# A change to a kernel

A Trainium2 kernel in raw Bass. Each change is traced through the code before it is run; then its result is given, and at the end why.

## The inputs

From the reference program:

~~~python
D_MODEL = 1024
BATCH = 1
SEQ = 256
DEPTH = 2
PLE_DIM = 256
N_EVEN = (DEPTH + 1) // 2
N_ODD = DEPTH // 2
DA_HEADS = 4
DA_HEAD_DIM = 64
DA_V_DIM = 2 * DA_HEAD_DIM
DA_QK_WIDTH = DA_HEADS * 2 * DA_HEAD_DIM
DA_WIDTH = DA_HEADS * DA_V_DIM
ROPE_THETA = 500000.0
ROT_DIM = DA_HEAD_DIM // 4
Q_BLOCK = 128
SC_WIDTH = 512
SC_WIDTH_CONV = 3
EVEN_IN_WIDTH = 3 * DA_QK_WIDTH // 2 * 2 // 2 * 0 + DA_QK_WIDTH * 2 + DA_WIDTH + 3 * SC_WIDTH
GM_WIDTH = D_MODEL
GM_GROUPS = 8
GM_GROUP_CH = GM_WIDTH // GM_GROUPS
GM_CHUNK = 128
D_FF = 2816
N_EXPERTS = 8
TOP_K = 2
MOE_BLOCK = 256
RMS_EPS = 1e-6
LN_EPS = 1e-5
HEAD_DIM = 64
D_MIX = D_MODEL
N_MIXERS = 4
N_GROUP_HEADS = D_MIX // (N_MIXERS * HEAD_DIM)
QB = 128
NEG = -1e30
TINY = 1e-30
BIG = 1e9
SWA_HEADS = N_GROUP_HEADS
SWA_KV_HEADS = 2
SWA_WINDOW = 128
MLA_HEADS = N_GROUP_HEADS
MLA_Q_RANK = 3 * D_MODEL // 16
MLA_KV_RANK = D_MODEL // 8
MLA_NOPE = 64
MLA_ROPE = 32
MLA_V = 64
ROPE_THETA_2 = 10000.0
NSA_CMP_LEN = 32
def setup_inputs(seed=0):
    out = dict(first_inputs(seed))
    for name, value in second_inputs(seed + 1).items():
        if name != "x":
            out[name + "_2"] = value
    return out
def setup_inputs(seed=0):
    import zlib
    import numpy as np
    out = dict(_drawn_inputs(seed))
    spreads = {}
    factors = {'ln_ple': 3.44,
     'c_ln_b': 4.944,
     'norm_mix_g_2': 8.0,
     'norm_mlp_g_2': 4.542,
     'b_ada_2': 2.674,
     'swa_sinks_2': 28.112,
     'mla_q_norm_g_2': 8.0,
     'mla_kv_norm_g_2': 8.0,
     'nsa_cmp_pos_k_2': 8.0,
     'nsa_cmp_pos_v_2': 31.15,
     'nsa_cmp_k_w1_2': 4.334,
     'nsa_cmp_k_w2_2': 4.198,
     'final_norm_g_2': 8.293}
    for name, (base, spread) in spreads.items():
        noise = np.random.default_rng([zlib.crc32(name.encode()), seed]).standard_normal(out[name].shape)
        drawn = base * np.exp(spread * noise) if base else spread * noise
        out[name] = jnp.asarray(drawn.astype(out[name].dtype))
    for name, factor in factors.items():
        out[name] = (out[name] * factor).astype(out[name].dtype)
    return out
~~~

## The kernel

This version passes the check below. Parts that the changes do not touch are left out, as marked.

~~~python
import math
from contextlib import ExitStack
import numpy as np
import concourse.bass as bass
from concourse import mybir
F32 = mybir.dt.float32
F32R = mybir.dt.float32r
I32 = mybir.dt.int32
U32 = mybir.dt.uint32
ALU = mybir.AluOpType
ACT = mybir.ActivationFunctionType
AX = mybir.AxisListType
P = 128
D = 1024
S = 256
KT = D // P
QB = S // P
BANK = 512
# ... lines 19 to 21 left out
PAIRS = 3
MOE_PAIRS = 4
F1 = 2816
NE = 8
# ... lines 26 to 52 left out
W_CIN = W_PLE0 + 5
W_COUT = W_CIN + 8
# ... lines 55 to 88 left out
def buffers_of_halves():
    moe = range(2 * W_MOE, 2 * W_PLE1)
    buffer = [(m - moe.start) % MOE_PAIRS if m in moe else m % PAIRS for m in range(2 * SLOTS)]
    held, before = {}, []
    for m, b in enumerate(buffer):
        before.append(held.get(b, -1))
        held[b] = m
    return buffer, before
# ... lines 97 to 117 left out
for _n, _w in [("gain", 80), ("subln", 1), ("conv", 12), ("invf", 1), ("bs", 8), ("router", 64),
               ("iota", 8), ("c", 8), ("bada", 64), ("mlag", 6), ("pos", 64), ("nsac", 2 * NCMP), ("ident", P),
               ("qscale", 6), ("cmpw2", 2 * 192), ("before", P), ("slot", 2 * P), ("rot0", P), ("rotm", P), ("cosm", S), ("sinm", S),
               ("alibi", 2 * S), ("causal", 2 * S), ("window", 2 * S), ("ple", 4 * S)]:
    COLS[_n] = (_at, _at + _w)
    _at += _w
# ... lines 124 to 130 stand in the diff
SCALED_AT = {k: 3 * i for i, k in enumerate(k for k in range(10) if k not in RAW)}
ROOTS_AT = {2: 5, 3: 7, 5: 12}
NORMS = ["mix0", "ffn0", "ple0", "mix1", "ffn1", "ple1", "b0mix", "b0mlp", "b1mix", "b1mlp"]
def attention_groups(block_layer):
    if block_layer is None:
# ... lines 136 to 149 left out
def build(nc, a, out):
    stream, consts, pos, c_in_row, lam_in, ln_rows, w_s, sinks, bada_rows, fin_row, x_in = (
        a[n] for n in ("stream", "consts", "pos", "c", "lam", "ln_rows", "w_s", "sinks", "bada_rows", "fin_row", "x"))
    with ExitStack() as ctx:
        def sb(name, shape, dt=F32):
            return ctx.enter_context(nc.sbuf_tensor(name, shape, dt))
        def sem(name):
            return ctx.enter_context(nc.semaphore(name))
        ps = ctx.enter_context(nc.psum_tensor("ps", [P, 8, BANK], F32))
        ring = sb("ring", [P, RING, SLOT])
        w_hi = sb("w_hi", [P, PAIRS, HALF], F32R)
        w_lo = sb("w_lo", [P, PAIRS, HALF], F32R)
        x_hi = sb("x_hi", [P, KT, S], F32R)
        x_lo = sb("x_lo", [P, KT, S], F32R)
        h_hi = sb("h_hi", [P, 2, BANK], F32R)
        h_lo = sb("h_lo", [P, 2, BANK], F32R)
        resid = sb("resid", [P, QB, D])
        xT = sb("xT", [P, KT, S])
# ... lines 168 to 172 left out
        ones = sb("ones", [P, P])
        stat = sb("stat", [P, 16])
# ... lines 175 to 189 left out
        top = sb("top", [P, QB, 8])
        topi = sb("topi", [P, QB, 8], U32)
        route = sb("route", [P, QB, 4, 8])
        logit = sb("logit", [P, QB, 8])
        member = sb("member", [P, QB, NE])
        place = sb("place", [P, QB, NE + 1])
# ... lines 196 to 200 left out
        most = sb("most", [P, 8])
# ... lines 202 to 206 left out
        def col(name, a=0, n=None):
            lo, hi = COLS[name]
            return con[:, lo + a:(lo + a + n if n is not None else hi)]
        ident = col("ident")
# ... lines 211 to 216 left out
        v_rows = arena[:, 2048:4096].rearrange("p (b n) -> p b n", b=QB)
# ... lines 218 to 249 left out
        y_hi = nc.alloc_sbuf_tensor_at("y_hi", [P, D], F32R, offset=top_at)
        y_lo = nc.alloc_sbuf_tensor_at("y_lo", [P, D], F32R, offset=top_at + 4 * D)
        y_slots = nc.alloc_sbuf_tensor_at("y_slots", [P, D], F32, offset=top_at)
        x_store = nc.dram_tensor("x_store", (NE * P, D), F32, kind="Internal").ap()
        y_store = nc.dram_tensor("y_store", ((NE - 1) * P, D), F32, kind="Internal").ap()
        pickT = h_hi[:, 0, 256:512]
        probT = nc.alloc_sbuf_tensor_at("probT", [P, 2, 8, P], F32, offset=top_at)
        scratch = xT[:, :, :].rearrange("p k s -> p (k s)")
        blk = scratch[:, 1024:1536].rearrange("p (v l n) -> p v l n", v=2, n=16)
        def half_buffer(m):
            b = BUFFER[m]
            return (w_hi[:, b, :], w_lo[:, b, :]) if b < PAIRS else (w_hi3[:, :], w_lo3[:, :])
        def bank(b, n=1):
# ... lines 263 to 276 left out
        consts_made = sem("consts_made")
        root_asked = sem("root_asked")
        root_ready = sem("root_ready")
        rows_scaled = sem("rows_scaled")
        rowsT_ready = sem("rowsT_ready")
# ... lines 282 to 287 stand in the diff
        out_ready = sem("out_ready")
        squared = sem("squared")
        normed = sem("normed")
        projT_kept = sem("projT_kept")
        vrows_kept = sem("vrows_kept")
# ... lines 293 to 318 left out
        resid_ready = sem("resid_ready")
# ... lines 320 to 328 left out
        logits_ready = sem("logits_ready")
        route_asked = sem("route_asked")
        route_exp = sem("route_exp")
# ... lines 332 to 384 left out
        dve_step = sem("dve_step")
# ... lines 386 to 400 left out
        def bc(ap, n):
            return ap.unsqueeze(2).broadcast_to([ap.shape[0], ap.shape[1], n])
# ... lines 403 to 406 left out
        def _(sp):
            sp.dma_start(resid[:, :, :], x_in.rearrange("(b p) n -> p b n", p=P)).then_inc(resid_in, 16)
# ... lines 409 to 429 left out
        def _(pe):
# ... lines 431 to 437 left out
            unsplit = [None]
            def keep_warm(n, b):
                for _ in range(n):
                    pe.matmul(ps[:, b, :], x_hi[:, 6, 0:P], x_lo[:, 4:6, :].rearrange("p a s -> p (a s)"),
                              start=True, stop=True)
            def rowsT(k):
                def turn(t, f):
                    at = ps[:, 4 + f // 2, (f % 2) * S + t * P:(f % 2) * S + (t + 1) * P]
                    c = slice(f * P, (f + 1) * P)
                    return pe.transpose(at, (resid if k == 6 or k in RAW else rows)[:, t, c], ident)
                def scaled(n):
                    if k in RAW:
# ... lines 450 to 456 stand in the diff
                    turn(0, f)
                scaled(2)
                for f in range(KT):
                    if f == 4:
                        if k in RAW:
                            scaled(3)
                        for late in range(4, KT):
                            turn(0, late)
                        if k not in RAW:
                            scaled(3)
# ... lines 467 to 474 stand in the diff
                    if k == KT - 1:
                        unsplit[0] = None
            def feature_tile(m, b, i):
                w = half_slot(m, KT)
                for k in range(KT):
                    x_tile(k)
                    last = product(ps[:, b, i * S:(i + 1) * S], [v[:, k, :] for v in w],
                                   (x_hi[:, k, :], x_lo[:, k, :]), k == 0, k == KT - 1)
# ... lines 483 to 496 left out
            def row_part(w, t, lhs, b0, start, stop):
                for h in range(2):
                    row_end[0] = product(ps[:, b0 + 2 * t + h, :], [v[:, t * P:(t + 1) * P] for v in lhs],
                                            [v[:, 0, h * BANK:(h + 1) * BANK] for v in w], start, stop)
# ... lines 501 to 717 left out
            def gated_transposes(t):
                pe.wait_ge(gated, t + 1)
                for half in range(2):
                    for i in range(4):
                        f = 4 * half + i
                        last = pe.transpose(ps[:, 2 * t + half, i * P:(i + 1) * P], rows[:, t, f * P:(f + 1) * P], ident)
                    last.then_inc(catT_ready, 1)
            u0, c0 = 2 * (W_CIN + 4), 2 * W_COUT
# ... lines 726 to 729 left out
            for t in range(QB):
                for k in range(5, KT):
                    if t == 0:
                        w.append(half_slot(u0 + k, 1))
                    if (t, k) == (1, KT - 1):
                        gated_transposes(0)
                    row_part(w[k - 5], t, (x_hi[:, k, :], x_lo[:, k, :]), 4, False, k == KT - 1)
# ... lines 737 to 749 left out
                    if (t, k) == (0, 2):
                        gated_transposes(1)
                    row_part(w[k], t, (x_hi[:, k, :], x_lo[:, k, :]), 4, k == 0, False)
                    if t == 1:
                        row_end[0].then_inc(half_done, 1)
# ... lines 755 to 775 stand in the diff
                for half_ in range(2):
                    for i in range(4):
                        f = 4 * half_ + i
                        for t in range(QB):
                            last = pe.matmul(ps[:, 6 + half_, i * P:(i + 1) * P], rows[:, t, f * P:(f + 1) * P],
                                             sel[:, t, :], start=t == 0, stop=t == 1)
                    last.then_inc(w.gather_ready, 1)
            def turn_slots(e):
                pe.wait_ge(x_slots_in, 16 * e)
                for half_ in range(2):
                    for i in range(4):
                        f = 4 * half_ + i
                        last = pe.transpose(ps[:, 6 + half_, i * P:(i + 1) * P], x_slots[:, f * P:(f + 1) * P], ident)
                    last.then_inc(moe.gather_ready, 1)
            def moe_up(m, k0, s, c0):
                w = half_slot(m, 2)
                for i in range(2):
                    k = k0 + i
                    last = product(ps[:, s % 2, :], [v[:, k, c0:c0 + P] for v in (x_hi, x_lo)],
                                   [v[:, i, :] for v in w], k == 0, k == KT - 1)
                last.then_inc(half_done, 1)
            def moe_turn(s):
                pe.wait_ge(moe.hid_ready, s + 1)
                for i in range(2):
                    c = 256 * (s % 2) + i * P
                    last = pe.transpose(ps[:, 2, c:c + P], hid_rows[:, s % 2, i * P:(i + 1) * P], ident)
# ... lines 802 to 1107 left out
        def _(dve):
            steps = [0]
            def link(ins):
                steps[0] += 1
                ins.then_inc(dve_step, 1)
                dve.wait_ge(dve_step, steps[0])
# ... lines 1114 to 1136 left out
            def split_to(m_end):
                for m in range(split_at[0], min(m_end, split_end[0])):
                    if m % 2 == 0:
                        for slot in ada_before(m // 2):
                            fold(slot)
                    dve.wait_ge(hi_ready, m + 1)
                    a = m % 2 * HALF
                    hi, lo = half_buffer(m)
                    q = PLACE["work", m // 2]
                    dve.tensor_tensor(lo, ring[:, q % RING, a:a + HALF], hi.bitcast(F32), ALU.subtract)\
                        .then_inc(lo_ready, 1)
                    split_at[0] = m + 1
# ... lines 1149 to 1155 left out
            def root(src, n, scale, eps):
                dve.tensor_scalar(stat[:, 0:n], src, scale, eps, ALU.mult, ALU.add).then_inc(root_asked, 1)
                roots[0] += 1
                dve.wait_ge(root_ready, roots[0])
# ... lines 1160 to 1162 left out
            def ask_root(k, t):
                if k == 6:
                    sum_of_squares(6, 2 * t + 2)
                    m, q = stat[:, 2 * t:2 * t + 1], stat[:, 2 * t + 1:2 * t + 2]
                    dve.tensor_scalar(m, stat[:, 8 + 2 * t:9 + 2 * t], 1.0 / D, RMS_EPS, ALU.mult, ALU.add)
                    link(dve.tensor_scalar(q, stat[:, 9 + 2 * t:10 + 2 * t], 1.0 / D, None, ALU.mult))
                    ins = dve.scalar_tensor_tensor(out=q, in0=m, scalar=RMS_EPS, in1=q, op0=ALU.mult, op1=ALU.add)
                elif t == 0:
                    if SQUARES[k] == 2:
                        link(dve.tensor_tensor_reduce(out=rows[:, 0, :], in0=resid[:, 0, :], in1=resid[:, 0, :],
                                                      scale=1.0, scalar=0.0, op0=ALU.mult, op1=ALU.add,
                                                      accum_out=stat[:, 8:9]))
                    else:
                        sum_of_squares(k, 1)
                    ins = dve.tensor_scalar(stat[:, 0:1], stat[:, 8:9], 1.0 / D, RMS_EPS, ALU.mult, ALU.add)
                else:
                    sum_of_squares(k, SQUARES[k] - 1)
                    link(dve.tensor_scalar(stat[:, 1:2], stat[:, 9:10], 1.0 / D, RMS_EPS, ALU.mult, ALU.add))
                    sum_of_squares(k, SQUARES[k])
                    ins = dve.scalar_tensor_tensor(out=stat[:, 1:2], in0=stat[:, 10:11], scalar=1.0 / D,
                                                   in1=stat[:, 1:2], op0=ALU.mult, op1=ALU.add)
                ins.then_inc(root_asked, 1)
                roots[0] += 1
                asked[t] = roots[0]
            asked = [0, 0]
            def scale(k, t):
                dve.wait_ge(root_ready, asked[t])
                if k == 10:
                    dve.scalar_tensor_tensor(out=rows[:, t, :], in0=resid[:, t, :], scalar=stat[:, t:t + 1],
                                             in1=ln_g, op0=ALU.mult, op1=ALU.mult).then_inc(out_ready, 1)
                else:
                    r = stat[:, 2 * t + 1:2 * t + 2] if k == 6 else stat[:, t:t + 1]
                    src, dst = (rows, resid) if k == 6 else (resid, rows)
                    if k == 4:
                        dve.wait_ge(moe_gain_in, 16)
                        for c in (slice(0, BANK), slice(BANK, D)):
                            ins = dve.scalar_tensor_tensor(out=rows[:, t, c], in0=resid[:, t, c], scalar=r,
                                                           in1=moe_gain[:, c], op0=ALU.mult, op1=ALU.mult)
                            if (t, c.start) != (0, 0):
                                ins.then_inc(rows_scaled, 1)
                        return
                    for c in [slice(0, D)] if t == 0 else [slice(0, BANK), slice(BANK, D)]:
                        dve.tensor_scalar(dst[:, t, c], src[:, t, c], r, None, ALU.mult).then_inc(rows_scaled, 1)
            def norm(k, gain, shift=None, next_half=None, before=None, between=None, early=False):
                if not early and k not in RAW:
                    ask_root(k, 1)
                if before is not None:
                    before()
                if next_half is not None:
                    split_to(next_half)
                if k not in RAW:
                    scale(k, 1)
                if next_half is not None:
# ... lines 1216 to 1227 stand in the diff
                                      shift[:, f:f + 1], ALU.mult, ALU.add).then_inc(gained, 1)
                turns = {0: (0, 1), 2: (4,), 3: (5,)} if shift is not None else {}
                for f in range(KT):
                    for ahead_ in turns.get(f, ()):
                        modulate(ahead_)
                    dve.wait_ge(normed_hi, KT * NORM_AT[k] + (f + 1 if shift is not None else f // 2 * 2 + 2))
                    hi = x_hi[:, f, :].bitcast(F32)
                    if shift is not None:
                        if f in OWN_TILES:
                            dve.wait_ge(gained, GAINED_AT[k] + OWN_TILES.index(f) + 1)
                        else:
                            dve.wait_ge(modulated, 4 * (k - 6) + ACT_TILES.index(f) + 1)
                        ins = dve.tensor_tensor(x_lo[:, f, :], xT[:, f, :], hi, ALU.subtract)
                    else:
                        ins = dve.scalar_tensor_tensor(out=x_lo[:, f, :], in0=ps[:, 4 + f // 2, (f % 2) * S:(f % 2 + 1) * S],
                                                       scalar=gain[:, f:f + 1], in1=hi, op0=ALU.mult, op1=ALU.subtract)
                    ins.then_inc(normed, 1)
            def gain(k):
                return col("gain", 8 * k, 8)
            branches = [0]
            def add_branch(k, end, gate=None, first_half=0, b0=4):
                split_to(2 * end)
                branches[0] += 1
                for t in range(QB):
# ... lines 1252 to 1256 left out
                    if gate is not None:
                        link(dve.tensor_tensor(rows[:, t, :], src, gate, ALU.mult))
                        src = rows[:, t, :]
                    soon = gate is None or first_half
                    if t == 0:
# ... lines 1262 to 1275 stand in the diff
                ask_root(k, 1)
            def attention_parts(layer):
                groups = attention_groups(layer)
                base = GROUP_BASE[0 if layer is None else layer + 1]
                def soften(i):
# ... lines 1281 to 1293 left out
                    if kind in ("diff", "mla"):
                        table = col("causal", qb * S, kw)
                    else:
                        table = {"swa": col("window", qb * S, kw), "nsac": col("nsac", qb * NCMP, NCMP)}\
                            .get(kind, col("alibi", qb * S, kw))
                    for u in range(4):
                        o = head_of(kind, u)
                        slope = SLOPES[{"swa": 0, "moba": 2}.get(kind, 1) + 3 * o]
                        scale = {"mla": 96.0 ** -0.5, "diff": 0.125}.get(kind, slope)
# ... lines 1303 to 1375 left out
            def keep_gated(t):
                for half in range(2):
                    dve.wait_ge(catT_hi, 2 + 2 * t + half + 1)
                    at = slice(None), slice(4 * half, 4 * half + 4), slice(t * P, (t + 1) * P)
                    dve.tensor_tensor(x_lo[at], ps[:, 2 * t + half, :].rearrange("p (f s) -> p f s", f=4),
                                      x_hi[at].bitcast(F32), ALU.subtract).then_inc(catT_kept, 1)
            def keep_cat(count, before, gain=None):
                for n in range(count):
                    dve.wait_ge(catT_hi, before + n + 1)
# ... lines 1385 to 1394 left out
            def first_heads(before):
                for t in range(QB):
                    dve.wait_ge(catT_hi, before + t + 1)
                    hi, lo = (v.rearrange("p (a b) s -> p a b s", b=2)[:, 0:4:3, :, t * P:(t + 1) * P]
                              for v in (x_hi, x_lo))
                    dve.tensor_tensor(lo, ps[:, t, :].rearrange("p (a b s) -> p a b s", a=2, b=2), hi.bitcast(F32),
                                      ALU.subtract).then_inc(catT_kept, 1)
            def two_heads(f0, b, before):
                dve.wait_ge(catT_hi, before + 1)
                hi, lo = (v[:, f0:f0 + 2, :].rearrange("p f (t s) -> p t f s", t=2) for v in (x_hi, x_lo))
                dve.tensor_tensor(lo, ps[:, b, :].rearrange("p (t f s) -> p t f s", t=2, f=2), hi.bitcast(F32),
                                  ALU.subtract).then_inc(catT_kept, 1)
# ... lines 1407 to 1411 left out
            def scale_columns(l, i):
                dve.wait_ge(ada_taken, 2 * l + i + 1)
                dve.scalar_tensor_tensor(out=modg[:, i, :], in0=ada[:, 16 * i + 8:16 * i + 16], scalar=1.0,
                                         in1=gain(6 + 2 * l + i), op0=ALU.add, op1=ALU.mult).then_inc(modg_ready, 1)
                dve.wait_ge(modg_ready, 2 * l + i + 1)
            dve.memset(ones[:, :], 1.0).then_inc(consts_made, 1)
# ... lines 1418 to 1515 left out
            dve.tensor_scalar(stat[:, 0:8], stat[:, 8:16], 1.0 / P, RMS_EPS, ALU.mult, ALU.add).then_inc(root_asked, 1)
            roots[0] += 1
            split_to(reach(2 * (W_BCH + 4) + 1))
            dve.wait_ge(root_ready, roots[0])
# ... lines 1520 to 1538 left out
            def split_ple(layer):
                split(h_hi[:, 0, :], h_lo[:, 0, :], col("ple", 2 * S * layer, 2 * S)).then_inc(ple_split, 1)
# ... lines 1541 to 1544 left out
            def ple(layer, k, last=None):
# ... lines 1546 to 1548 left out
                for t in range(QB):
# ... lines 1550 to 1553 left out
                    for half in range(2):
# ... lines 1555 to 1558 left out
                        ins.then_inc(resid_ready, 1)
                        if last is not None and half == 1:
                            dve.wait_ge(resid_ready, 4 * (k - 1) + 2 * t + 2)
# ... lines 1562 to 1576 left out
            for t in range(QB):
                dve.wait_ge(gelu_done, 2 * t + 2)
                for half in range(2):
                    ins = dve.bn_stats(bn[:, t, half, :], v_rows[:, t, half * BANK:(half + 1) * BANK])
                link(ins)
                link(dve.bn_aggr(mv[:, t, :], bn[:, t].rearrange("p a b -> p (a b)")))
                link(dve.tensor_copy(stat[:, 8 + t:9 + t], mv[:, t, 1:2]))
            dve.tensor_scalar(stat[:, 4:6], stat[:, 8:10], 1.0, LN_EPS, ALU.mult, ALU.add).then_inc(root_asked, 1)
            roots[0] += 1
            split_to(reach(u0 + 1))
            dve.wait_ge(root_ready, roots[0])
            dve.wait_ge(ln_in, 16 * 3)
            for t in range(QB):
                split_to(reach(u0 + 2 * t + 1))
                link(dve.tensor_scalar(v_rows[:, t, :], v_rows[:, t, :], mv[:, t, 0:1], stat[:, 4 + t:5 + t],
                                       ALU.subtract, ALU.mult))
                link(dve.tensor_tensor(v_rows[:, t, :], v_rows[:, t, :], ln_g, ALU.mult))
                split_to(reach(u0 + 2 * t + 2))
                dve.tensor_tensor(v_rows[:, t, :], v_rows[:, t, :], ln_b, ALU.add).then_inc(vn_ready, 1)
            split_to(reach(u0 + 5))
            for t in range(QB):
                for half in range(2):
                    dve.wait_ge(gelu_done, 4 + 2 * t + half + 1)
                    dve.wait_ge(spatial_ready, 2 * t + half + 1)
                    for i in range(4):
                        g = 4 * half + i
                        ins = dve.scalar_tensor_tensor(out=rows[:, t, g * P:(g + 1) * P],
                                                       in0=ps[:, 2 * t + half, i * P:(i + 1) * P],
                                                       scalar=col("bs", g, 1), in1=u_rows[:, t, g * P:(g + 1) * P],
                                                       op0=ALU.add, op1=ALU.mult)
                ins.then_inc(gated, 1)
                split_to(reach(u0 + 6 + 2 * t))
# ... lines 1609 to 1626 stand in the diff
            link(dve.reciprocal(prob[3], prob[2]))
            dve.tensor_tensor(prob[4], prob[1], prob[3], ALU.mult)
            for t in range(QB):
                for n in range(2):
                    ins = dve.tensor_scalar(route[:, t, 2 + n, :], col("iota"), route[:, t, 0, n:n + 1],
                                            None, ALU.is_equal)
            link(ins)
            link(dve.tensor_tensor(member[:, :, :], route[:, :, 2, :], route[:, :, 3, :], ALU.add))
            for t in range(QB):
                for n in range(2):
                    dve.tensor_copy(chosen[:, t, n, :], route[:, t, 2 + n, :])
                    ins = dve.tensor_scalar(route[:, t, 2 + n, :], route[:, t, 2 + n, :], route[:, t, 1, 3 + n:4 + n],
                                            None, ALU.mult)
# ... lines 1640 to 1651 stand in the diff
            dve.wait_ge(routed, 1)
            def select(w, n):
                rank = col("slot", w.chunk * P, P)
                e = slice(n, n + 1) if isinstance(n, int) else bass.ds(n, 1)
                for t in range(QB):
                    pl = place[:, t, e]
# ... lines 1658 to 1661 left out
            def take(w, counts, c0=0):
                for h in range(2):
                    dve.wait_ge(w.gathered_hi, counts[h])
                    f = slice(4 * h, 4 * h + 4)
                    dve.tensor_tensor(x_lo[:, f, c0:c0 + P], ps[:, 6 + h, :].rearrange("p (f c) -> p f c", f=4), x_hi[:, f, c0:c0 + P].bitcast(F32),
                                      ALU.subtract).then_inc(w.gathered_lo, 1)
            def find_spots():
                over, at = spots[:, 0], spots[:, 1]
                dve.tensor_scalar(over, place[:, :, 0:NE], float(P), float(1 << 16), ALU.is_ge, ALU.mult)
                link(dve.scalar_tensor_tensor(out=at, in0=rep(col("iota"), QB), scalar=float(P), in1=place[:, :, 0:NE],
# ... lines 1672 to 1676 left out
                link(dve.tensor_reduce(spot.rearrange("p b c -> p (b c)"), chosen.rearrange("p b c e -> p (b c) e"),
                                       AX.X, ALU.add))
                dve.tensor_copy(spot_i[:, :, :], spot[:, :, :]).then_inc(spots_ready, 1)
            def merge_picked(t, n):
# ... lines 1681 to 1684 left out
                dve.scalar_tensor_tensor(out=resid[:, t, :], in0=picked[:, t, n, :], scalar=route[:, t, 1, 3 + n:4 + n],
                                         in1=resid[:, t, :], op0=ALU.mult, op1=ALU.add).then_inc(tokens_merged, 1)
            def moe_lo(s):
                dve.wait_ge(moe.hidT_hi, s + 1)
                c = 256 * (s % 2)
                dve.tensor_tensor(h_lo[:, s % 2, 0:256], ps[:, 2, c:c + 256], h_hi[:, s % 2, 0:256].bitcast(F32),
                                  ALU.subtract).then_inc(moe.hidT_lo, 1)
# ... lines 1692 to 1724 left out
            def more_experts(w):
                select(w, 0)
                take(w, [1, 2])
                dve.memset(most[:, 2:3], 0.0).then_inc(w.merged, 1)
# ... lines 1729 to 1732 left out
            def expert(w, turn, x, at):
                def e(per, plus):
                    return turn * (2 * per) + (x * per + plus)
                def ahead(halves):
                    for m in range(at[0], min(x * EH + halves + PAIRS, BODY)):
                        dve.wait_ge(w.hi_ready, turn * BODY + (2 * w.first + m + 1))
                        a = m % 2 * HALF
                        dve.tensor_tensor(w_lo[:, m % PAIRS, :], ring[:, m // 2 % RING, a:a + HALF],
                                          w_hi[:, m % PAIRS, :].bitcast(F32), ALU.subtract).then_inc(w.lo_ready, 1)
                        at[0] = m + 1
                def lo(j):
                    dve.wait_ge(w.hidT_hi, e(J1, j + 1))
                    c = 256 * (j % 2)
                    dve.tensor_tensor(h_lo[:, j % 2, 0:256], ps[:, 2, c:c + 256], h_hi[:, j % 2, 0:256].bitcast(F32),
                                      ALU.subtract).then_inc(w.hidT_lo, 1)
# ... lines 1748 to 1775 left out
            def gain_finals(t):
                dve.wait_ge(fin_in, 16)
                dve.tensor_tensor(rows[:, t, :], resid[:, t, :], ln_g, ALU.mult).then_inc(finals_gained, 1)
# ... lines 1779 to 1785 left out
            with dve.If(fitting(dve)):
                split_y(NE - 1)
                split_to(2 * W_PLE1 + 1)
                for t in range(QB):
                    moe_merge(NE - 1, t).then_inc(resid_ready, 2)
# ... lines 1791 to 1794 left out
            with dve.Else():
# ... lines 1796 to 1801 left out
                dve.memset(most[:, 1:2], 0.0).then_inc(resid_ready, 4)
# ... lines 1803 to 1912 left out
        def _(act):
            steps = [0]
            def link(ins):
                steps[0] += 1
                ins.then_inc(act_step, 1)
                act.wait_ge(act_step, steps[0])
            split_at, split_end = [0], [2 * W_PLE1]
            def split_to(m_end):
                for m in range(split_at[0], min(m_end, split_end[0])):
                    q, a = PLACE["work", m // 2], m % 2 * HALF
                    act.wait_ge(landed[q % RING], 16 * (q // RING + 1))
                    if BEFORE[m] >= 0:
                        act.wait_ge(half_done, BEFORE[m] + 1)
                    act.activation(half_buffer(m)[0], ring[:, q % RING, a:a + HALF], ACT.Copy).then_inc(hi_ready, 1)
                    split_at[0] = m + 1
# ... lines 1928 to 1930 left out
            def square(src, junk, n):
                act.activation(junk, src, ACT.Square, accum_out=stat[:, n:n + 1]).then_inc(squared, 1)
            def roots_of(k):
                act.wait_ge(root_ready, ROOTS_AT[k] + 2)
            def square_rows(k, splits=None):
                added = 4 * (k - 1)
                halves = [slice(h * BANK, (h + 1) * BANK) for h in range(2)]
                if k == 6:
                    for t in range(QB):
                        act.wait_ge(resid_ready, added + 2 * t + 2)
                        square(resid[:, t, :], scratch[:, t * D:(t + 1) * D], 8 + 2 * t)
                        act.wait_ge(finals_gained, t + 1)
                        act.wait_ge(squared, sum(SQUARES[:k]) + 2 * t + 1)
                        square(rows[:, t, :], scratch[:, t * D:(t + 1) * D], 9 + 2 * t)
                        if t == 0:
                            split_to(splits)
                    return
                if SQUARES[k] == 3:
                    act.wait_ge(resid_ready, added + 2)
                    square(resid[:, 0, :], scratch[:, 0:D], 8)
                if splits is not None:
                    split_to(splits)
                for h in range(2):
                    if k:
                        act.wait_ge(resid_ready, added + 3 + h)
                    square(resid[:, 1, halves[h]], scratch[:, D + h * BANK:D + (h + 1) * BANK], 9 + h)
            def norm_hi(k, splits=None, between=None):
# ... lines 1958 to 1963 left out
                def tile_(f):
                    act.wait_ge(rowsT_ready, 4 * k + f // 2 + 1)
# ... lines 1966 to 1973 left out
                for f in range(KT):
                    if k < 6:
                        ins = act.activation(x_hi[:, f, :], tile_(f), ACT.Copy, scale=col("gain", 8 * k + f, 1))
                    else:
                        if f in turns:
                            modulate(turns[f])
                        if f in OWN_TILES:
                            act.wait_ge(gained, GAINED_AT[k] + OWN_TILES.index(f) + 1)
# ... lines 1982 to 1994 left out
            act.activation(csilu[:, :], col("c"), ACT.Silu).then_inc(csilu_ready, 1)
            def keep_tiles(dst, count, n0, first=0):
                for s in range(first, count):
                    slots_done(n0 + s + 1)
                    act.activation(dst[:, 2 * s:2 * s + 2, :].rearrange("p a s -> p (a s)"),
                                   ps[:, s % 4, :], ACT.Copy).then_inc(projT_kept, 1)
# ... lines 2001 to 2016 left out
            def attention_parts(layer):
# ... lines 2018 to 2030 left out
                def keep(i):
# ... lines 2032 to 2038 left out
                    act.activation(probT[0:kp, g % 2, 0:4 * nkb, :].rearrange("p a b -> p (a b)"),
                                   bank(4, 2)[0:kp, 0:4 * nkb * P], ACT.Copy).then_inc(probT_kept, 1)
                return exps, keep
            def keep_heads(gain):
                for t in range(QB):
                    act.wait_ge(catT_ready, t + 1)
                    act.activation(h_hi[:, :, :].rearrange("p a (b s) -> p (a b) s", b=2)[:, :, t * P:(t + 1) * P],
                                   ps[:, 4 + 2 * t, :].rearrange("p (f s) -> p f s", f=4),
                                   ACT.Copy, scale=gain).then_inc(catT_hi, 1)
            def keep_cat(count, before, gain=None):
                for n in range(count):
                    act.wait_ge(catT_ready, before + n + 1)
                    t, half = (n, 0) if count == 2 else (n // 2, n % 2)
                    act.activation(x_hi[:, 4 * half:4 * half + 4, t * P:(t + 1) * P],
                                   ps[:, 4 + 2 * t + half, :].rearrange("p (f s) -> p f s", f=4),
                                   ACT.Copy, scale=1.0 if gain is None else gain).then_inc(catT_hi, 1)
            def first_heads(before):
                for t in range(QB):
                    act.wait_ge(catT_ready, before + t + 1)
# ... lines 2058 to 2060 left out
            def two_heads(f0, b, before):
                act.wait_ge(catT_ready, before + 1)
                act.activation(x_hi[:, f0:f0 + 2, :].rearrange("p f (t s) -> p t f s", t=2),
                               ps[:, b, :].rearrange("p (t f s) -> p t f s", t=2, f=2), ACT.Copy).then_inc(catT_hi, 1)
# ... lines 2065 to 2075 left out
            act.activation(lam[:, 2:4], lam[:, 0:2], ACT.Exp).then_inc(lam_exp, 1)
            slots_done(W_V + 2)
            act.activation(v1.rearrange("p b n -> p (b n)"), bank(0, 2), ACT.Copy).then_inc(vrows_kept, 1)
# ... lines 2079 to 2110 left out
            def ple(layer):
                slots_done((W_PLE0, W_PLE1)[layer] + 4)
                roots_of((2, 5)[layer])
                for b in range(4):
                    act.activation(rows[:, b // 2, (b % 2) * BANK:(b % 2 + 1) * BANK], ps[:, b, :], ACT.Sigmoid,
                                   scale=stat[:, b // 2:b // 2 + 1]).then_inc(ple_gated, 1)
# ... lines 2117 to 2125 left out
            norm_hi(3, 2 * W_CIN + PAIRS)
# ... lines 2127 to 2130 left out
            act.dma_start(x_store.rearrange("(e p) n -> p e n", p=P),
                          x_slots.unsqueeze(1).broadcast_to([P, NE, D])).then_inc(store_cleared, 16)
            def gelu(dst, b0, t):
                for half in range(2):
                    act.activation(dst[:, t, half * BANK:(half + 1) * BANK], ps[:, b0 + 2 * t + half, :], ACT.Gelu,
                                   scale=stat[:, t:t + 1]).then_inc(gelu_done, 1)
            def keep_gated(t):
                for half in range(2):
                    act.wait_ge(catT_ready, 2 + 2 * t + half + 1)
                    act.activation(x_hi[:, 4 * half:4 * half + 4, t * P:(t + 1) * P],
                                   ps[:, 2 * t + half, :].rearrange("p (f s) -> p f s", f=4), ACT.Copy).then_inc(catT_hi, 1)
# ... lines 2142 to 2145 left out
            gelu(v_rows, 0, 0)
            split_to(reach(u0))
            gelu(v_rows, 0, 1)
# ... lines 2149 to 2151 left out
            split_to(reach(u0 + 7))
            keep_gated(0)
            act.wait_ge(half_done, u0 + KT)
            gelu(u_rows, 4, 1)
            split_to(reach(u0 + KT))
# ... lines 2157 to 2167 stand in the diff
                    f = slice(4 * h, 4 * h + 4)
                    act.activation(x_hi[:, f, c0:c0 + P], ps[:, 6 + h, :].rearrange("p (f c) -> p f c", f=4), ACT.Copy)\
                        .then_inc(w.gathered_hi, 1)
            def moe_hi(s):
                act.wait_ge(moe.hidT_ready, s + 1)
                c = 256 * (s % 2)
                act.activation(h_hi[:, s % 2, 0:256], ps[:, 2, c:c + 256], ACT.Copy).then_inc(moe.hidT_hi, 1)
            def keep_y(e):
# ... lines 2176 to 2179 left out
                for h in range(2):
                    act.activation(to[:, h * BANK:(h + 1) * BANK], ps[:, 4 + h, :], ACT.Copy).then_inc(moe.y_kept, 1)
            def moe_step(s):
# ... lines 2183 to 2191 left out
                if e == NE - 1 and j == 5:
                    act.wait_ge(moe.selT_ready, 1)
                    act.activation(pickT, ps[:, 3, 0:256], ACT.Copy).then_inc(moe.selT_kept, 1)
# ... lines 2195 to 2202 left out
            def expert(w, turn, x, at):
                def e(per, plus):
                    return turn * (2 * per) + (x * per + plus)
                def ahead(halves):
                    for m in range(at[0], min(x * EH + halves + PAIRS, BODY)):
# ... lines 2208 to 2210 left out
                        if m >= PAIRS:
                            act.wait_ge(w.done, turn * BODY + (2 * w.first + m + 1 - PAIRS))
# ... lines 2213 to 2219 left out
                def hi(j):
                    act.wait_ge(w.hidT_ready, e(J1, j + 1))
                    c = 256 * (j % 2)
                    act.activation(h_hi[:, j % 2, 0:256], ps[:, 2, c:c + 256], ACT.Copy).then_inc(w.hidT_hi, 1)
# ... lines 2224 to 2265 left out
            for l in range(2):
# ... lines 2267 to 2276 left out
                act.activation(v2.rearrange("p b n -> p (b n)"), bank(4, 2), ACT.Copy).then_inc(vrows_kept, 1)
# ... lines 2278 to 2284 left out
                def keep_queries():
                    act.wait_ge(half_done, h0 + 2 * B_SMALL + 1)
                    act.activation(qm.rearrange("p h s -> p (h s)"), bank(2, 2), ACT.Copy).then_inc(mlaheads_kept, 1)
# ... lines 2288 to 2291 left out
                def keep_values():
                    act.wait_ge(half_done, h0 + 2 * B_SMALL + 2)
                    act.activation(vm.rearrange("p b n -> p (b n)"), bank(2), ACT.Copy).then_inc(mlaheads_kept, 1)
# ... lines 2295 to 2298 left out
                def keep_columns():
                    act.wait_ge(cmpT_ready, l + 1)
                    act.activation(hidc[:, :, 0:NCMP], ps[:, 7, 0:32].rearrange("p (v n) -> p v n", v=2)[:, :, 0:NCMP],
                                   ACT.Copy).then_inc(cmpact_ready, 1)
                def keep_blocks():
                    act.wait_ge(cmp_ready, l + 1)
                    link(act.activation(kcmp[:, 0:NCMP], ps[:, 7, 32:32 + NCMP], ACT.Copy))
                    act.activation(vcmp[0:NCMP, :], ps[0:NCMP, 7, 64:128], ACT.Copy).then_inc(cmp_kept, 1)
# ... lines 2307 to 2353 left out
        def _(pool):
# ... lines 2355 to 2357 left out
            def root(at, w):
                pool.wait_ge(root_asked, roots[0] + 1)
                pool.tensor_tensor(stat[:, at:at + w], stat[:, at:at + w], neghalf[:, 0:w], ALU.pow)\
                    .then_inc(root_ready, 1)
# ... lines 2362 to 2429 left out
        both = np.concatenate([w[:, 256 * j:256 * (j + 1)] for w in (w1, w3)], 1)
# ... lines 2431 to 2512 left out
    half = 8
# ... lines 2514 to 2519 left out
    con["router"] = row_tiles(np.asarray(i["router_w"])[0], KT)
# ... lines 2521 to 2597 left out
~~~

## The check

Each version is built for the chip and then run in the instruction-level simulator with its race detector on. The run must end, and the outputs must be finite and agree with the reference within bounds. A version can fail by a data race, a semaphore race, a deadlock, NaN or inf, wrong values, a read of memory that it has not written, or a refusal by the build. The simulator fills memory that was never written with NaN and refuses most reads of bytes that still belong to an earlier tile. The race detector takes semaphore waits and drains, with what follows from them, as order. Queue order serves between TensorE's matmuls and transposes, except in the row-tile case below; on another engine it does not order a compute instruction's write after an earlier compute instruction's read, whatever the distance. It also counts as data races, when nothing orders them, two engines on one PSUM bank and 32-partition quadrant, reads included; two matmuls from different row tiles of one tiling mode into one bank and quadrant; and two Pool instructions in which different Q7 cores both read or both write the same 16 partitions, the cores being counted from each operand's start partition. A wait on an engine's compute instruction covers its earlier compute instructions. Most reads of SBUF or PSUM bytes last written under another tensor's name are refused, padding included.

## Change 1, to the kernel above

~~~diff
--- before.py
+++ after.py
@@ -124,7 +124,7 @@
 NCOLS = _at
 FIRST_COLS = COLS["cmpw2"][0]
 NORM_AT = {k: i for i, k in enumerate((0, 1, 2, 3, 5, 6, 7, 8, 9))}
-GAINED_AT = {4: 0, 6: 4, 7: 8, 8: 12, 9: 16}
+GAINED_AT = {6: 0, 7: 4, 8: 8, 9: 12}
 OWN_TILES, ACT_TILES = (0, 1, 4, 5), (2, 3, 6, 7)
 SQUARES = (2, 3, 3, 3, 3, 3, 4, 3, 3, 3, 3)
 RAW = (2, 3, 5)
@@ -282,6 +282,7 @@
         gained = sem("gained")
         normed_hi = sem("normed_hi")
         first_rows = sem("first_rows")
+        router_rows = sem("router_rows")
         finals_gained = sem("finals_gained")
         modg_ready = sem("modg_ready")
         modulated = sem("modulated")
@@ -450,7 +451,7 @@
                         pe.wait_ge(resid_ready, 4 * (k - 1) + 1 + n)
                     else:
                         pe.wait_ge(rows_scaled, SCALED_AT[k] + n)
-                if k in (1, 4, 6, 7, 9):
+                if k in (1, 6, 7, 9):
                     keep_warm(18, 6 if k in (7, 9) else 2)
                 scaled(1)
                 for f in range(4):
@@ -467,8 +468,7 @@
                     last = turn(1, f)
                     if f % 2:
                         last.then_inc(rowsT_ready, 1)
-                if k != 4:
-                    unsplit[0] = KT * NORM_AT[k]
+                unsplit[0] = KT * NORM_AT[k]
             def x_tile(k):
                 if unsplit[0] is not None:
                     pe.wait_ge(normed, unsplit[0] + k + 1)
@@ -755,21 +755,27 @@
             for k in (3, 4):
                 row_tile(c0 + k, (x_hi[:, k, :], x_lo[:, k, :]), 4, False, False)
             last_rows(c0 + 5, [(x_hi[:, k, :], x_lo[:, k, :]) for k in range(5, KT)], 4, False)
-            rowsT(4)
-            keep_warm(4, 2)
-            pe.wait_ge(gained, GAINED_AT[4] + 4)
+            for t in range(QB):
+                for half in range(2):
+                    pe.wait_ge(resid_ready, 4 * 3 + (2, 3 + half)[t])
+                    for i in range(4):
+                        f = 4 * half + i
+                        last = pe.transpose(ps[:, 2 * t + half, i * P:(i + 1) * P], resid[:, t, f * P:(f + 1) * P], ident)
+                    last.then_inc(rowsT_ready, 1)
             for t in range(QB):
                 for k in range(KT):
-                    last = pe.matmul(ps[:, 0, t * 8:(t + 1) * 8], xT[:, k, t * P:(t + 1) * P],
+                    if k % 4 == 0:
+                        pe.wait_ge(router_rows, 2 * t + k // 4 + 1)
+                    last = pe.matmul(ps[:, 4, t * 8:(t + 1) * 8], xT[:, k, t * P:(t + 1) * P],
                                      col("router", k * 8, 8), start=k == 0, stop=k == KT - 1)
-            last.then_inc(logits_ready, 1)
+                last.then_inc(logits_ready, 1)
             keep_warm(18, 2)
             pe.wait_ge(member_ready, 1)
-            pe.matmul(ps[:, 1, 0:8], col("before"), member[:, 0, :], start=True, stop=True)
-            pe.matmul(ps[:, 1, 8:16], col("before"), member[:, 1, :], start=True, stop=False)
-            pe.matmul(ps[:, 1, 8:16], ones[:, :], member[:, 0, :], start=False, stop=True)
+            pe.matmul(ps[:, 5, 0:8], col("before"), member[:, 0, :], start=True, stop=True)
+            pe.matmul(ps[:, 5, 8:16], col("before"), member[:, 1, :], start=True, stop=False)
+            pe.matmul(ps[:, 5, 8:16], ones[:, :], member[:, 0, :], start=False, stop=True)
             for t in range(QB):
-                last = pe.matmul(ps[:, 1, 16:24], ones[:, :], member[:, t, :], start=t == 0, stop=t == 1)
+                last = pe.matmul(ps[:, 5, 16:24], ones[:, :], member[:, t, :], start=t == 0, stop=t == 1)
             last.then_inc(ranks_ready, 1)
             def gather(w, ready):
                 pe.wait_ge(w.sel_ready, ready)
@@ -1216,12 +1222,6 @@
                     split_to(next_half + 1)
                 if between is not None:
                     between()
-                if k == 4:
-                    for b in range(4):
-                        dve.wait_ge(rowsT_ready, 4 * k + b + 1)
-                        dve.tensor_copy(xT[:, 2 * b:2 * b + 2, :].rearrange("p f s -> p (f s)"), ps[:, 4 + b, :])\
-                            .then_inc(gained, 1)
-                    return
                 def modulate(f):
                     dve.wait_ge(rowsT_ready, 4 * k + f // 2 + 1)
                     dve.tensor_scalar(xT[:, f, :], ps[:, 4 + f // 2, (f % 2) * S:(f % 2 + 1) * S], gain[:, f:f + 1],
@@ -1262,14 +1262,14 @@
                         dve.tensor_tensor(resid[:, t, :], resid[:, t, :], src, ALU.add).then_inc(resid_ready, 2)
                         if first_half:
                             split_to(2 * end + first_half)
-                    if t == (0 if soon else 1) and k not in RAW:
+                    if t == (0 if soon else 1) and k not in RAW and k != 4:
                         ask_root(k, 0)
                     if t == 1:
                         for h in range(2):
                             c = slice(h * BANK, (h + 1) * BANK)
                             dve.tensor_tensor(resid[:, t, c], resid[:, t, c], src[:, c], ALU.add)\
                                 .then_inc(resid_ready, 1)
-                if k not in RAW:
+                if k not in RAW and k != 4:
                     scale(k, 0)
             def late_roots(k):
                 ask_root(k, 0)
@@ -1609,18 +1609,21 @@
                 keep_gated(t)
                 if t == 0:
                     split_to(reach(u0 + 7))
+            link(dve.tensor_tensor(col("router").rearrange("p (k e) -> p k e", e=NE),
+                                   col("router").rearrange("p (k e) -> p k e", e=NE), bc(gain(4), NE), ALU.mult))
             add_branch(4, W_COUT + 4, first_half=1)
-            norm(4, gain(4))
-            dve.wait_ge(logits_ready, 1)
-            link(dve.tensor_copy(logit[:, :, :].rearrange("p b e -> p (b e)"), ps[:, 0, 0:16]))
+            ask_root(4, 0)
+            scale(4, 0)
             for t in range(QB):
+                if t == 1:
+                    ask_root(4, 1)
+                dve.wait_ge(logits_ready, t + 1)
+                link(dve.tensor_copy(logit[:, t, :], ps[:, 4, t * 8:(t + 1) * 8]))
                 link(dve.max(top[:, t, :], logit[:, t, :]))
+                dve.tensor_tensor(route[:, t, 1, 0:1], top[:, t, 1:2], top[:, t, 0:1], ALU.subtract)\
+                    .then_inc(route_asked, 1)
                 link(dve.max_index(topi[:, t, :], top[:, t, :], logit[:, t, :]))
                 link(dve.tensor_copy(route[:, t, 0, :], topi[:, t, :]))
-                ins = dve.tensor_tensor(route[:, t, 1, 0:1], top[:, t, 1:2], top[:, t, 0:1], ALU.subtract)
-                if t == 0:
-                    link(ins)
-            ins.then_inc(route_asked, 1)
             dve.wait_ge(route_exp, 2)
             prob = [route[:, :, 1, n:n + 1].rearrange("p b o -> p (b o)") for n in range(5)]
             link(dve.tensor_scalar(prob[2], prob[1], 1.0, None, ALU.add))
@@ -1640,12 +1643,13 @@
             link(ins)
             link(dve.tensor_tensor(route[:, :, 2, :], route[:, :, 2, :], route[:, :, 3, :], ALU.add))
             dve.memset(most[:, 0:1], 0.0).then_inc(member_ready, 1)
+            scale(4, 1)
             dve.wait_ge(ranks_ready, 1)
             dve.tensor_copy(gate[:, :, 0:NE], route[:, :, 2, :])
-            link(dve.tensor_copy(place[:, :, 0:NE], ps[:, 1, 0:16].rearrange("p (b e) -> p b e", b=QB)))
+            link(dve.tensor_copy(place[:, :, 0:NE], ps[:, 5, 0:16].rearrange("p (b e) -> p b e", b=QB)))
             dve.memset(gate[:, :, NE:NE + 1], 0.0)
             dve.memset(place[:, :, NE:NE + 1], -1.0)
-            link(dve.tensor_reduce(most[:, 0:1], ps[:, 1, 16:24], AX.X, ALU.max))
+            link(dve.tensor_reduce(most[:, 0:1], ps[:, 5, 16:24], AX.X, ALU.max))
             link(dve.tensor_copy(most_i[:, :], most[:, 0:1]))
             link(dve.tensor_scalar(member[:, :, :], member[:, :, :], -1000.0, 1000.0, ALU.mult, ALU.add))
             dve.tensor_tensor(place[:, :, 0:NE], place[:, :, 0:NE], member[:, :, :], ALU.add).then_inc(routed, 1)
@@ -2157,11 +2161,24 @@
             act.wait_ge(vn_ready, 2)
             act.dma_start(moe_gain, ln_rows[2].partition_broadcast(P)).then_inc(moe_gain_in, 16)
             keep_gated(1)
+            split_to(2 * (W_COUT + 4))
+            act.wait_ge(resid_ready, 4 * 3 + 2)
+            square(resid[:, 0, :], v_rows.rearrange("p b n -> p (b n)")[:, 0:D], 8)
             split_to(2 * (W_COUT + 4) + 1)
-            square_rows(4, 2 * (W_COUT + 4) + PAIRS)
-            act.wait_ge(route_asked, 1)
             for t in range(QB):
-                act.activation(route[:, t, 1, 1:2], route[:, t, 1, 0:1], ACT.Exp).then_inc(route_exp, 1)
+                for half in range(2):
+                    act.wait_ge(rowsT_ready, 4 * 4 + 2 * t + half + 1)
+                    act.activation(xT[:, 4 * half:4 * half + 4, t * P:(t + 1) * P],
+                                   ps[:, 2 * t + half, :].rearrange("p (f s) -> p f s", f=4), ACT.Copy)\
+                        .then_inc(router_rows, 1)
+            for half in range(2):
+                square(resid[:, 1, half * BANK:(half + 1) * BANK], v_rows.rearrange("p b n -> p (b n)")[:, D + half * BANK:D + (half + 1) * BANK], 9 + half)
+            split_to(2 * (W_COUT + 4) + PAIRS)
+            act.wait_ge(root_ready, 12)
+            for t in range(QB):
+                act.wait_ge(route_asked, t + 1)
+                act.activation(route[:, t, 1, 1:2], route[:, t, 1, 0:1], ACT.Exp, scale=stat[:, t:t + 1])\
+                    .then_inc(route_exp, 1)
             def take(w, counts, c0=0):
                 for h in range(2):
                     act.wait_ge(w.gather_ready, counts[h])
~~~

### Trace

1. The hunks, in order.
   - `GAINED_AT` drops key 4 and shifts the rest down by 4. Semaphore `router_rows` is added.
   - In `rowsT`, 4 leaves the keep-warm list and the `unsplit` guard.
   - PE: `rowsT(4)` becomes transposes of raw `resid` into banks 0-3. Router logits move from bank 0 to bank 4, with `logits_ready` now incremented once per `t`. Rank sums move from bank 1 to bank 5.
   - DVE: the `gained` copies into `xT` go. `add_branch` skips `ask_root`/`scale` for k=4. `col("router")` is multiplied by `gain(4)` in place. The logits, top-2 and `route_asked` run per `t`, and `scale(4, 1)` comes after `member_ready`. `place` and `most` read bank 5.
   - ACT: squares use `v_rows` as junk, four copies fill `xT` with `router_rows` increments, and Exp takes `scale=stat[:, t:t+1]`.

2. `gained` counts. The removed block gave 4 increments for k=4. With it gone, k=6 starts at 0 and each later norm adds four `OWN_TILES`: 0, 4, 8, 12. The new table agrees.

3. `rowsT_ready` and `resid_ready`. Earlier k leave `rowsT_ready` at 16, and the new loop adds four (17 to 20), matching ACT's `4 * 4 + 2 * t + half + 1`. `resid_ready` starts at 12. Branch t=0 adds 2, giving 14; the t=1 halves give 15 and 16. PE waits 14, 14, 15, 16, and half 0 reads columns 0-511 of `resid`, which is what 15 covers. These counts close.

4. Is the scaled router ordered before PE reads it? The in-place multiply is `link`ed, then `add_branch` raises `resid_ready`. PE transposes wait on that, so the router matmuls follow the multiply. Shapes: 64 columns viewed as [P,8,8] against `bc(gain(4), NE)` [P,8,8], all SBUF F32 on DVE. This is legal and ordered.

5. Are banks 0-3 free for the transposes? Their last readers are the two `keep_gated` sides; the output product reads `x_hi`/`x_lo` for both token blocks. The PE line waiting on `catT_kept` lies in left-out code, so it is not shown. ACT's copies then wait on `rowsT_ready`, and `keep_warm(18, 2)` rewrites bank 2 only after PE has waited for `router_rows` 4, which covers ACT's reads of banks 2 and 3.

6. Is bank 4 free of the branch when router matmuls begin? `add_branch` with the default `b0=4` reads the branch product there. PE has waited `resid_ready` 16 before its last transposes, so every branch read is done. This entry to bank 4 closes.

7. Now the per-`t` loop inside bank 4. PE runs:
   `last = pe.matmul(ps[:, 4, t * 8:(t + 1) * 8], ...)`, with `pe.wait_ge(router_rows, 2 * t + k // 4 + 1)` at k=0 and k=4, then `last.then_inc(logits_ready, 1)`.
   - t=0: waits 1 and 2, writes columns 0-7 of bank 4, raises `logits_ready` to 1.
   - t=1: waits 3 and 4, writes columns 8-15 of bank 4, raises it to 2.

   DVE at t=0 runs `dve.wait_ge(logits_ready, 0 + 1)` and then `tensor_copy(logit[:, 0, :], ps[:, 4, 0:8])`. Once `logits_ready` is 1, DVE may read bank 4 on all 128 partitions while PE writes bank 4 on all 128 partitions. The columns are disjoint, but the Trainium skill's PSUM page says collisions go by bank and quadrant, not by address, and that they raise an error and give colliding readers wrong data.

8. Does some chain put PE's t=1 matmuls after DVE's t=0 copy?
   - PE's only waits there are `router_rows` 3 and 4. ACT raises them after `rowsT_ready` 19 and 20, which come from PE transposes issued before any router matmul.
   - ACT's earlier waits are `resid_ready` 14, split waits and `rowsT_ready`, none fed by the DVE logit copy.
   - DVE's later signals, `route_asked` and the second root's request, come after the copy, but PE does not wait on them before t=1.

   So nothing orders the read with the writes.

   In the other direction, DVE waits only for 1 and the t=1 matmuls come after that increment. The old code had a single `logits_ready` increment after both groups, and one read of `ps[:, 0, 0:16]`; that protection is gone. The pair stays unordered.

9. Can DVE's delay hide it? DVE must pass `scale(4, 0)` and its root first, so the copy may run late, but a delay is not an order, and between these two engines the race detector accepts only waits and drains, with what follows from them.

10. The remaining places.
    - Roots: k=3 starts at 7, so 9 after it, 10 after the LN root, 11 and 12 after k=4. `ROOTS_AT[5]` = 12 agrees with ACT's `wait_ge(root_ready, 12)`.
    - Deadlock: `ask_root(4, 1)` on DVE needs ACT's t=1 squares, which follow four `xT` copies needing only PE transposes; PE needs only `resid_ready` 16. No cycle. DVE's `split_to(2 * end + 1)` needs ACT's split after the first square, which needs only `resid_ready` 14. This also closes.
    - `v_rows` as junk: `keep_gated(1)` on ACT waits on transposes that follow `gated`, which follows `spatial_ready`, so the spatial matmuls have finished reading.
    - Values: the row scale is positive, so the raw top-2 order holds, and Exp of the difference times `stat[:, t]` restores the norm. The gain is folded into the router.
    - Bank 5 is written after `member_ready`, itself after both logit copies, and is read after `ranks_ready`.
    - `rows_scaled` for k=4 still gets three increments.

11. Forecast. Counts, values and progress come out right. The fault is the split of the logits into two signalled halves in one bank: the DVE read of `ps[:, 4, 0:8]` against the TensorE writes of `ps[:, 4, 8:16]`, unordered on every schedule. The race detector should report a PSUM bank conflict.

Verdict before the run: it fails with a data race (chance of passing: 5 in 100).

### Result

The version failed with a data race.

~~~text
PsumBankConflict: PSUM bank conflict (core 0): DVE READ(ps) and the earlier PE WRITE(ps) both use PSUM bank 4, partitions 0-31, and nothing orders them: the earlier instruction is PE instruction #2582 and engine DVE is only synchronized with PE instructions through #2574.
Prior Instruction I-4386 :  PE Matmult out=[dt.float32@ps_set+2056:[[4096, 128], [1, 8]]] in=[dt.float32@con_set+158:[[4576, 128], [1, 8]], dt.float32@xT_set+1920:[[2048, 128], [1, 128]]] start_tensor_calc=False stop_tensor_calc=True tile_size=(128, 128) tile_position=(0, 0)  update:S[logits_ready]++1
Current Instruction I-15825 : DVE TensorCopy wait:S[logits_ready]>=1 out=[dt.float32@logit_set:[[16, 128], [1, 8]]] in=[dt.float32@ps_set+2048:[[4096, 128], [1, 8]]]  update:S[dve_step]++1
~~~

## Trying a fix

Steps 7 and 8 found this. DVE's `tensor_copy` at `ps_set+2048` (t=0) waits `logits_ready>=1`, PE #2574; PE #2582 is the k=7, t=1 matmul at `ps_set+2056`. Both use bank 4. The second block needs its own bank; 5 is free until the ranks.

~~~diff
--- before.py
+++ after.py
@@ -767,5 +767,5 @@
                     if k % 4 == 0:
                         pe.wait_ge(router_rows, 2 * t + k // 4 + 1)
-                    last = pe.matmul(ps[:, 4, t * 8:(t + 1) * 8], xT[:, k, t * P:(t + 1) * P],
+                    last = pe.matmul(ps[:, 4 + t, t * 8:(t + 1) * 8], xT[:, k, t * P:(t + 1) * P],
                                      col("router", k * 8, 8), start=k == 0, stop=k == KT - 1)
                 last.then_inc(logits_ready, 1)
@@ -1619,5 +1619,5 @@
                     ask_root(4, 1)
                 dve.wait_ge(logits_ready, t + 1)
-                link(dve.tensor_copy(logit[:, t, :], ps[:, 4, t * 8:(t + 1) * 8]))
+                link(dve.tensor_copy(logit[:, t, :], ps[:, 4 + t, t * 8:(t + 1) * 8]))
                 link(dve.max(top[:, t, :], logit[:, t, :]))
                 dve.tensor_tensor(route[:, t, 1, 0:1], top[:, t, 1:2], top[:, t, 0:1], ALU.subtract)\
~~~

PE fills bank 4 for t=0 and bank 5 for t=1, so the t=0 read meets no later write in its bank. Branch reads of bank 5 end before `resid_ready` 16. The rank sums rewrite bank 5 only after `member_ready`, which follows the linked t=1 copy. No count or space changes. The remaining risk is a hidden conflict over `v_rows`, `rows` or `moe_gain`, whose uses are partly left out. Chance of passing: 82 in 100.

The patched version passed the check.

The pass confirms that a bank per block removes the conflict; the patched version was not run on a chip. The patch cures the fault and adds no wait: `logits_ready` still rises once per `t`, and the t=1 matmuls may still overlap the t=0 copy. It gives up only the single bank for both blocks. The try says that the second block needs its own bank, but that was one choice: a PE wait for the t=0 copy before the t=1 matmuls, or a DVE wait for both groups before its first read, would also order the pair. The try also says that the t=0 read meets no later write in its bank. PE does write bank 4 again for the expert outputs, which `keep_y` reads as `ps[:, 4 + h, :]`, but only after its wait for `member_ready`, which follows the t=0 copy. That the branch reads of bank 5 end before `resid_ready` 16 leaned on left-out lines of `add_branch`. No other printed place needs the same mend.

## Why change 1 failed

The deciding rule, from the check and from the PSUM page of the Trainium skill, is that two engines conflict by bank and 32-partition quadrant, disjoint columns included. Before the change one increment followed both groups, ahead of the single read of `ps[:, 0, 0:16]`. That page measured PSUM_COLLISION and wrong read data for overlapping accesses, so a run on the chip could go wrong; whether these two overlap there was not run.

The trace in hindsight. Steps 7 and 8 decided it, and both hold.

Step 5 rested on left-out lines for the `catT_kept` wait, as it said. Step 6 rested on the partly left-out body of `add_branch`, which it did not say. The patched version keeps the transposes into banks 0-3 and the t=0 logits in bank 4, as well as the counts, root numbers and junk squares of steps 2, 3 and 10, so its pass settles those doubts for the simulator; nothing was run on a chip.

To carry over. When one completion signal over several matmul groups is split so that a reader can start after the first, and the reader is on another engine, check that the later groups write another PSUM bank or other 32-partition quadrants, or wait for that reader, or that the reader waits for them; disjoint columns of one bank and quadrant are not enough.
